# A change to a kernel

A Trainium2 kernel in raw Bass. Each change is traced through the code before it is run; then its result is given, and at the end why.

## The inputs

From the reference program:

~~~python
D_MODEL = 1024
BATCH = 1
SEQ = 512
DEPTH = 1
PLE_DIM = 256
D_FF = 2816
GM_HEADS = 4
GM_HEAD_DIM = 128
GM_WIDTH = GM_HEADS * GM_HEAD_DIM
GM_CHUNK = 128
DN_HEADS = 4
DN_HEAD_DIM = 128
DN_WIDTH = DN_HEADS * DN_HEAD_DIM
DN_CHUNK = 64
N_DIR = 2
CONV_WIDTH = 5
MIX_WIDTH = GM_WIDTH + DN_WIDTH
EPS = 1e-6
SPLITS = (GM_WIDTH, 2 * GM_WIDTH, 2 * GM_WIDTH + 3 * DN_WIDTH, 2 * GM_WIDTH + 4 * DN_WIDTH,
          2 * GM_WIDTH + 4 * DN_WIDTH + N_DIR * DN_HEADS)
IN_COLS = 2 * GM_WIDTH + 4 * DN_WIDTH + 2 * N_DIR * DN_HEADS
kernel_name = 'hybrid_gmlp_gdn_macaron_encoder'
_drawn_inputs = setup_inputs
def setup_inputs(seed: int = 0) -> dict:
    key = jax.random.key(seed)
    ks = jax.random.split(key, 32)
    f32 = jnp.float32
    L = DEPTH
    def nrm(i, shape, scale):
        return jax.random.normal(ks[i], shape, f32) * scale
    def gain(i, shape):
        return 1.0 + nrm(i, shape, 0.05)
    x = nrm(0, (BATCH, SEQ, D_MODEL), 1.0)
    p = nrm(1, (DEPTH, BATCH, SEQ, PLE_DIM), 1.0)
    a_log = jnp.log(jax.random.uniform(ks[13], (L, N_DIR, DN_HEADS), f32, 1.0, 16.0))
    dt = jnp.exp(jax.random.uniform(ks[14], (L, N_DIR, DN_HEADS), f32, math.log(1e-3), math.log(1e-1)))
    dt_bias = dt + jnp.log(-jnp.expm1(-dt))
    return {
        'x': x,
        'p': p,
        'ffn1_norm': gain(2, (L, D_MODEL)),
        'ffn1_w_gate': nrm(3, (L, D_MODEL, D_FF), D_MODEL ** -0.5),
        'ffn1_w_up': nrm(4, (L, D_MODEL, D_FF), D_MODEL ** -0.5),
        'ffn1_w_down': nrm(5, (L, D_FF, D_MODEL), D_FF ** -0.5),
        'mix_norm': gain(6, (L, D_MODEL)),
        'w_in': nrm(7, (L, D_MODEL, IN_COLS), D_MODEL ** -0.5),
        'gm_ln_g': gain(8, (L, GM_HEADS, GM_HEAD_DIM)),
        'gm_ln_b': nrm(9, (L, GM_HEADS, GM_HEAD_DIM), 0.02),
        'gm_ws': nrm(10, (L, GM_HEADS, GM_CHUNK, GM_CHUNK), GM_CHUNK ** -0.5),
        'gm_bs': 1.0 + nrm(11, (L, GM_HEADS, GM_CHUNK), 0.1),
        'dn_conv_w': nrm(12, (L, CONV_WIDTH, 3 * DN_WIDTH), CONV_WIDTH ** -0.5),
        'dn_a_log': a_log,
        'dn_dt_bias': dt_bias,
        'dn_out_norm': gain(15, (L, DN_HEAD_DIM)),
        'w_out': nrm(16, (L, MIX_WIDTH, D_MODEL), MIX_WIDTH ** -0.5),
        'ffn2_norm': gain(17, (L, D_MODEL)),
        'ffn2_w_gate': nrm(18, (L, D_MODEL, D_FF), D_MODEL ** -0.5),
        'ffn2_w_up': nrm(19, (L, D_MODEL, D_FF), D_MODEL ** -0.5),
        'ffn2_w_down': nrm(20, (L, D_FF, D_MODEL), D_FF ** -0.5),
        'ple_proj': nrm(21, (L, PLE_DIM, D_MODEL), PLE_DIM ** -0.5),
        'ple_norm': gain(22, (L, D_MODEL)),
        'ple_gate_norm': gain(23, (L, D_MODEL)),
        'ple_gate_w': nrm(24, (L, D_MODEL, D_MODEL), D_MODEL ** -0.5),
        'ple_gate_b': nrm(25, (L, D_MODEL), 0.02),
        'final_norm': gain(26, (D_MODEL,)),
    }
def setup_inputs(seed=0):
    import zlib
    import numpy as np
    out = dict(_drawn_inputs(seed))
    spreads = {}
    factors = {'gm_ln_g': 3.47,
     'gm_ln_b': 8.0,
     'dn_out_norm': 3.674,
     'ffn2_norm': 3.811,
     'ple_norm': 10.168,
     'ple_gate_norm': 25.493,
     'ple_gate_b': 60.864}
    for name, (base, spread) in spreads.items():
        noise = np.random.default_rng([zlib.crc32(name.encode()), seed]).standard_normal(out[name].shape)
        drawn = base * np.exp(spread * noise) if base else spread * noise
        out[name] = __import__('jax').numpy.asarray(drawn.astype(out[name].dtype))
    for name, factor in factors.items():
        out[name] = (out[name] * factor).astype(out[name].dtype)
    return out
~~~

## The kernel

This version passes the check below. Parts that the changes do not touch are left out, as marked.

~~~python
import concourse.bass as bass
from concourse import mybir
from contextlib import ExitStack
P = 128
D = 1024
KT = D // P
T = 512
TT = T // P
FF = 2816
FP = FF // (2 * P)
HD = 4
NJ = 16
# ... lines 13 to 17 left out
WIN = F1 + 3 * FP
WOUT = WIN + 12
# ... lines 20 to 23 left out
B = 32
NB = P // B
NI = 2 * TT * HD * NB
assert NI == P
def build(nc, io):
# ... lines 29 to 31 left out
    with ctx:
        cursor = [(nc.sbuf_base + 63) // 64 * 64]
        def sb(name, shape, dt=f32, offset=None):
            n = 1 if dt == i8 else 4
            for s in shape[1:]:
                n *= s
            if offset is None:
                offset = cursor[0]
                cursor[0] += (n + 63) // 64 * 64
            return nc.alloc_sbuf_tensor_at(name, shape, dt, offset=offset)
        def sem(name):
            return ctx.enter_context(nc.semaphore(name))
        hT = sb("hT", [P, KT, T])
        x_at = cursor[0]
        xhi = sb("xhi", [P, KT, T], f32r)
        xlo = sb("xlo", [P, KT, T], f32r)
# ... lines 48 to 50 left out
        ident = sb("ident", [P, P])
        ones = sb("ones", [P, P])
        eps = sb("eps", [P, 1])
# ... lines 54 to 58 left out
        ss = sb("ss", [P, 8])
        std = sb("std", [P, 8])
        rstd = sb("rstd", [P, 8])
# ... lines 62 to 64 left out
        rrow = sqsum
# ... lines 66 to 91 left out
        nx_at = cursor[0]
        NTm = sb("NTm", [P, 2, HD, P])
        vn = sb("vn", [P, 2, HD, P])
        svb = sb("svb", [P, 2, T], offset=nx_at + 4096)
# ... lines 96 to 102 stand in the diff
        lrs = sb("lrs", [P, 16], offset=d_at + 5504)
        t_at = cursor[0]
        Tm = sb("Tm", [P, 2, HD, P])
        wsraw = sb("wsraw", [P, HD, P], offset=t_at)
        lng = sb("lng", [P, T], offset=t_at)
        lnb = sb("lnb", [P, T], offset=t_at + 2048)
        wsT = sb("wsT", [P, HD, P])
        xb = sb("xb", [P, 2, TT, HD, B])
        bsb = sb("bsb", [P, T])
        kkd = sb("kkd", [P, TT, HD, B], offset=uT_at)
        gsT = sb("gsT", [32, 2, P], offset=uT_at + 2048)
        Xi = sb("Xi", [P, B, B], offset=oT_at)
        Zi = sb("Zi", [P, B, B], offset=oT_at + 4096)
        prod = sb("prod", [P, 256], offset=zg_at)
# ... lines 117 to 122 left out
        Rm = sb("Rm", [P, 2, 2, HD, P], offset=x_at + 16384)
# ... lines 124 to 126 left out
        vg = sb("vg", [P, TT, T], offset=tmp_at)
# ... lines 128 to 135 left out
        eT = sb("eT", [P, KT, T])
        fbc = sb("fbc", [P, D])
        otile = sb("otile", [P, TT, D])
        fjunk = sb("fjunk", [P, TT, T])
# ... lines 140 to 142 left out
        ps = ctx.enter_context(nc.psum_tensor("ps", [P, 8, T], f32))
# ... lines 144 to 146 left out
        vec_in, bc_in, ab_in, ws_in, p_in, f_in = [sem(s) for s in ("vec_in", "bc_in", "ab_in", "ws_in", "p_in", "f_in")]
        g1_in, g1_tr, g1_done = sem("g1_in"), sem("g1_tr"), sem("g1_done")
        const_step, const_done = sem("const_step"), sem("const_done")
        xtr_done, vtr_done, hx_act, hx_dve, cols_done, ss0_done = [
            sem(s) for s in ("xtr_done", "vtr_done", "hx_act", "hx_dve", "cols_done", "ss0_done")]
        gr_done, silu_done, ur_done, gu_done, guhi_done, gulo_done = [
            sem(s) for s in ("gr_done", "silu_done", "ur_done", "gu_done", "guhi_done", "gulo_done")]
        rr_done, y_used = sem("rr_done"), sem("y_used")
        z_scaled, ab_scaled, pair_scaled = sem("z_scaled"), sem("ab_scaled"), sem("pair_scaled")
        out_done, h_done, sq_done, acc_done = [sem(s) for s in ("out_done", "h_done", "sq_done", "acc_done")]
        stats_done, std_done, rstd_done, rb_done = [sem(s) for s in ("stats_done", "std_done", "rstd_done", "rb_done")]
        xhi_done, x_ready = sem("xhi_done"), sem("x_ready")
# ... lines 159 to 172 stand in the diff
            sem(s) for s in ("grow_done", "kk_done", "kq_done", "dpre_done", "dm_done", "em_done", "pm_done", "nt_done")]
        qd_done, o_tr, o_init = sem("qd_done"), sem("o_transposed"), sem("o_init")
        t_mm, t_copy, w_mm, x_upd, wt_mm, y_upd = [sem(s) for s in ("t_mm", "t_copy", "w_mm", "x_upd", "wt_mm", "y_upd")]
        s_zero, ks_mm, r_done, v_mm, vn_done, vs_done, o_mm, s_mm, s_upd, o_acc = [
# ... lines 177 to 186 stand in the diff
        own = lambda d, b: slice(64 * d + 16 * b, 64 * d + 16 * b + 16)
        ch = lambda jj: jj if jj >= 8 else (jj + 4) % 8
        BANK = [(o + 4) % 8 for o in range(KT)]
        def square_sum(eng, E, og, o):
# ... lines 191 to 193 left out
            E.tensor_tensor(out=sqsum[:], in0=tmp[:, 0, :] if o == 1 else sqsum[:], in1=tmp[:, o % 4, :], op=ALU.add).then_inc(acc_done, 1)
# ... lines 195 to 199 left out
        def _(sp):
# ... lines 201 to 227 left out
            for t in range(TT):
                sp.dma_start(xtok[:, t, :], xv[:, t, :]).then_inc(x_in[t], 16)
# ... lines 230 to 233 left out
            for s, c0 in enumerate((0, 256)):
                load(WIN + 6 + s, (WIN + 6 + s) % 2, wi[:, c0:c0 + 256].rearrange("(k p) n -> p k n", p=P))
            for s in range(2):
                load(WIN + 8 + s, (WIN + 8 + s) % 2, wi[512 * s:512 * (s + 1), 512:1024].rearrange("(k p) n -> p k n", p=P), 512)
            for s, c0 in enumerate((2560, 2816)):
# ... lines 239 to 244 stand in the diff
                load(GATE + s, (GATE + s) % 2, col_pair(io["ple_gate_w"][0], s))
            ov = io["out"][0].rearrange("(t p) n -> p t n", p=P)
            for t in range(TT):
                sp.wait_ge(f_out, t + 1)
                sp.wait_ge(f_half, t + 1)
                sp.dma_start(ov[:, t, :], otile[:, t, :]).then_inc(stored, 16)
            sp.wait_ge(stored, 16 * TT)
        @block.gpsimd
        def _(pool):
# ... lines 254 to 277 left out
            for l in range(2):
                s = B << l
                v = lev[:, l, :, :].rearrange("p d (b e r) -> p d b e r", e=2, r=s)
                for d in range(2):
# ... lines 282 to 284 left out
                    lo = s if d == 0 else 0
                    sel(part, [[-2 * s, P // (2 * s)], [0, s]], -lo, 1, ALU.is_ge, 0.0)
                    sel(part, [[2 * s, P // (2 * s)], [0, s]], lo + s - 1, -1, ALU.is_ge, 0.0)
            pool.wait_ge(const_step, step[0])
            pool.sem_inc(const_done, 1)
            for o in range(1, KT):
                square_sum(pool, nc.gpsimd, 0, o)
# ... lines 292 to 298 stand in the diff
            pool.dma_start(bsb[:], io["gm_bs"].rearrange("a h d -> a (h d)").broadcast_to([P, T])).then_inc(bc_in, 16)
            pool.wait_ge(ws_tr, 1)
            pool.dma_start(lng[:], io["gm_ln_g"].rearrange("a h d -> a (h d)").broadcast_to([P, T])).then_inc(bc_in, 16)
            pool.dma_start(lnb[:], io["gm_ln_b"].rearrange("a h d -> a (h d)").broadcast_to([P, T])).then_inc(bc_in, 16)
            nc.gpsimd.memset(St[:], 0.0).then_inc(s_zero, 1)
            pool.wait_ge(kkd_done, 16)
            pool.dma_start(io["kk_rows"], kkd[:].rearrange("p c h i -> p (c h) i")).then_inc(kk_stored, 16)
            pool.wait_ge(kk_stored, 16)
# ... lines 307 to 340 stand in the diff
                    pool.wait_ge(em_done, it + 1)
                    if pr >= 2:
                        pool.wait_ge(o_mm, it - 3)
# ... lines 344 to 348 left out
            pool.dma_start(fbc[:], io["final_norm"].rearrange("(a n) -> a n", a=1).broadcast_to([P, D])).then_inc(f_in, 16)
        @block.tensor
        def _(pe):
            mm = nc.tensor.matmul
            def three(out, whi_, wlo_, hi_, lo_, start, stop):
                mm(out, whi_, hi_, start=start, stop=False)
                mm(out, whi_, lo_, start=False, stop=False)
                return mm(out, wlo_, hi_, start=False, stop=stop)
# ... lines 357 to 460 left out
            for s in range(6):
# ... lines 462 to 473 left out
                if s == 0:
                    pe.wait_ge(ws_in, 16)
                    for h in range(HD):
# ... lines 477 to 492 stand in the diff
                        if c >= 2:
                            pe.wait_ge(kkd_done, 4 * (c - 1))
                        for h in range(HD):
                            last = mm(ps[:, 5 + c % 2, h * P:(h + 1) * P], kT[:, h, c * P:(c + 1) * P], kT[:, h, c * P:(c + 1) * P], start=True, stop=True)
                        last.then_inc(kkd_mm, 1)
                if s == 4:
# ... lines 499 to 501 left out
                    mm(ps[:, 7, 96:128], ones[:], gg, start=True, stop=True).then_inc(cum_done, 1)
# ... lines 503 to 529 left out
            for s in range(2):
                n = WIN + 10 + s
                pe.wait_ge(lo_done, n + 1)
                pe.wait_ge(ugelu, s + 1)
# ... lines 534 to 540 stand in the diff
            def heads(bank, lhs, rhs_, done, start=True, stop=True):
                for h in range(HD):
                    last = mm(ps[:, bank, h * P:(h + 1) * P], lhs(h), rhs_(h), start=start, stop=stop)
# ... lines 544 to 561 left out
            def kq(pr, x):
                c, tok = toks(pr, x)
                pe.wait_ge(nt_done, 2 * pr + x + 1)
                heads(2 + x, lambda h: kT[:, h, tok], lambda h: qT[:, h, tok], kq_done)
            def transpose_blocks(pr, x):
                pe.wait_ge(r_init, 2 * pr + x + 1)
                pe.wait_ge(em_done, 2 * pr + x + 1)
                for h in range(HD):
                    last = nc.tensor.transpose(ps[:, x, h * P:(h + 1) * P], Rm[:, pr % 2, x, h], ident[:])
                last.then_inc(o_tr, 1)
            def t_step(pr, li, x):
                if li == 0:
                    pe.wait_ge(o_init, 2 * pr + x + 1)
                else:
                    pe.wait_ge(x_upd, 2 * pr + x + 1)
                heads(x, lambda h: NTm[:, x, h], lambda h: X(pr, x)[:, h], t_mm)
            def w_step(pr, x):
                pe.wait_ge(t_copy, 4 * pr + x + 1)
                pe.wait_ge(pm_done, 2 * pr + x + 1)
                heads(2 + x, lambda h: Y(pr, x)[:, h], lambda h: Tm[:, x, h], w_mm)
# ... lines 582 to 588 left out
            def ks_step(pr, x):
                c, tok = toks(pr, x)
                pe.wait_ge(s_upd, 2 * pr - 1 + x) if pr else pe.wait_ge(s_zero, 1)
                heads(6 + x, lambda h: kT[:, h, tok], lambda h: St[:, x, h], ks_mm)
            def v_step(pr, x):
                pe.wait_ge(y_upd, 4 * pr + 3 + x)
                pe.wait_ge(r_done, 2 * pr + x + 1)
                heads(6 + x, lambda h: Y(pr, x)[:, h], lambda h: rhs[:, x, h], v_mm)
            def s_step(pr, x):
                c, tok = toks(pr, x)
                pe.wait_ge(vs_done, 2 * pr + x + 1)
                heads(6 + x, lambda h: ktok[:, c, h], lambda h: vs[:, x, h], s_mm)
            def o_step(pr, x):
                it = 2 * pr + x
# ... lines 603 to 610 left out
            both = (0, 1)
            for pr in range(TT + 1):
                sc, iv = pr - 1, pr < TT
# ... lines 614 to 616 left out
                if iv:
                    for x in both:
                        grow(pr, x)
                    if pr == 0:
# ... lines 621 to 652 stand in the diff
                        wt_step(pr, 0, x)
                    for x in both:
# ... lines 655 to 660 stand in the diff
                for k in range(k0, k1):
                    pe.wait_ge(y_ready, k + 1)
                    for f in range(2):
                        last = three(ps[:, BANK[2 * s + f], :], wcol(whi, n)[:, k, f * P:(f + 1) * P], wcol(wlo, n)[:, k, f * P:(f + 1) * P],
                                     xhi[:, k, :], xlo[:, k, :], k == 0, k == KT - 1)
# ... lines 666 to 741 left out
        def _(act):
# ... lines 743 to 802 left out
            for k in range(2, KT, 2):
                A(hT[:, k, :], ps[:, k, :], ACT.Copy).then_inc(hx_act, 1)
# ... lines 805 to 810 left out
            A(cols[:, 8:109], ps[:, 4, 0:101], ACT.Copy).then_inc(cols_done, 1)
            act.wait_ge(p_tr, 1)
            A(pTf[:], ps[:, 6:8, :], ACT.Copy).then_inc(p_copy, 1)
            ffn(0, F1)
            hi(WIN, WIN % 2)
# ... lines 816 to 821 stand in the diff
            def ktok_evac(jj):
                act.wait_ge(tok_tr, jj + 1)
                A(ktok[:, :, jj, :], ps[:, 5 + jj % 2, :].rearrange("p (c d) -> p c d", c=TT), ACT.Copy).then_inc(ktok_done, 1)
            def kkd_evac(c):
                act.wait_ge(kkd_mm, c + 1)
                for b in range(NB):
                    A(kkd[b * B:(b + 1) * B, c], ps[b * B:(b + 1) * B, 5 + c % 2, :].rearrange("p (h n) -> p h n", h=HD)[:, :, b * B:(b + 1) * B],
                      ACT.Copy).then_inc(kkd_done, 1)
            for s in range(6):
# ... lines 831 to 853 left out
                if s == 3:
                    abv = ps[:, 7, 0:64].rearrange("p (c j) -> p c j", j=16)
# ... lines 856 to 882 left out
            act.wait_ge(zi_dve, 3)
            A(Ei[:], Ei[:], ACT.Exp).then_inc(zi_exp, 1)
            act.wait_ge(kk_stored, 16)
            act.wait_ge(gin_in, 8 * 16)
            act.wait_ge(pair_scaled, 1)
            A(uT[:, 0:2, :], ps[:, 0:2, :], ACT.Gelu_apprx_tanh).then_inc(ugelu, 1)
            hi(WIN + 9, (WIN + 9) % 2)
            act.wait_ge(pair_scaled, 2)
            A(uT[:, 2:4, :], ps[:, 2:4, :], ACT.Gelu_apprx_tanh).then_inc(ugelu, 1)
            hi(WIN + 10, (WIN + 10) % 2)
            act.wait_ge(w_done, WIN + 10)
            act.wait_ge(tok_tr, 8)
# ... lines 895 to 908 stand in the diff
                for x in range(2):
                    it = 2 * pr + x
                    act.wait_ge(dpre_done, it + 1)
                    if pr:
                        act.wait_ge(qd_done, it - 1)
                    A(Em[:, x], ps4(x), ACT.Exp).then_inc(em_done, 1)
                    A(Dm[:, x], Dm[:, x], ACT.Exp).then_inc(dm_done, 1)
            def others(pr):
                for x in range(2):
                    act.wait_ge(o_tr, 2 * pr + x + 1)
                    A(Om[:, pr % 2, x], ps4(x), ACT.Copy).then_inc(o_init, 1)
# ... lines 920 to 926 left out
            def v_evac(pr):
                for x in range(2):
                    c, it = (pr, TT - 1 - pr)[x], 2 * pr + x
# ... lines 930 to 960 left out
            for h in range(HD):
                act.wait_ge(y_step, HD + h + 1)
                A(xhi[:, 4 + h, :], oT[:, h, :], ACT.Copy).then_inc(yhi_done, 1)
# ... lines 964 to 969 left out
            act.wait_ge(p_copy, 1)
            act.wait_ge(w_done, PROJ - 2)
            A(pThi[:], pTf[:], ACT.Copy).then_inc(pt_hi, 1)
            hi(PROJ, PROJ % 2)
            squares(2, G_GATE)
# ... lines 975 to 981 stand in the diff
                    act.wait_ge(e_acc, max(1, o - 4))
                A(tmp[:, o % 4, :], ps[:, BANK[o], :], ACT.Square).then_inc(e_sq, 1)
# ... lines 984 to 986 left out
            A(std[:, 4:8], ps[:, 2, 0:4], ACT.Sqrt, bias=eps[:], scale=1.0 / D).then_inc(e_std, 1)
            rows_copy(3, bank=1)
            hi(GATE + 2, GATE % 2)
            def scale_first(t):
                act.wait_ge(f_rstd, t + 1)
                A(otile[:, t, 0:T], otile[:, t, 0:T], ACT.Copy, scale=rstd[:, t:t + 1]).then_inc(f_out, 1)
            for o in range(KT):
                if o == 2:
                    hi(GATE + 3, (GATE + 1) % 2)
                if o == KT - 1:
# ... lines 997 to 1012 stand in the diff
            scale_first(TT - 1)
        @block.vector
        def _(dve):
            V = nc.vector
            stt = nc.vector.scalar_tensor_tensor
            def lo(n, p):
                dve.wait_ge(hi_done, n + 1)
                V.tensor_tensor(out=wlo[p][:], in0=raw[p][:], in1=whi[p][:].bitcast(f32), op=ALU.subtract).then_inc(lo_done, 1)
# ... lines 1021 to 1077 left out
            for k in range(4, KT):
                x_lo(0, k, G_FFN1)
            lo(F1 + 1, (F1 + 1) % 2)
# ... lines 1081 to 1088 stand in the diff
                dve.wait_ge(w_done, WIN + jj // 2 + 1)
                V.tensor_tensor(out=ps[:, jj % 4, :], in0=ps[:, jj % 4, :], in1=rrow[:], op=ALU.mult).then_inc(z_scaled, 1)
            def pair_scale(b, n, done):
                dve.wait_ge(w_done, n + 1)
                V.tensor_tensor(out=ps[:, b:b + 2, :], in0=ps[:, b:b + 2, :], in1=rrow[:].unsqueeze(1).broadcast_to([P, 2, T]),
                                op=ALU.mult).then_inc(done, 1)
# ... lines 1095 to 1106 left out
            def nkv_evac(jj):
                dve.wait_ge(tok_tr, jj - 3)
                V.tensor_tensor(out=nkv[:, :, jj - 8, :], in0=ps[:, 5 + jj % 2, :].rearrange("p (c d) -> p c d", c=TT),
                                in1=nk[:, (jj - 8) * 4:(jj - 7) * 4].unsqueeze(2).broadcast_to([P, TT, P]), op=ALU.mult).then_inc(nkv_done, 1)
            for s in range(6):
                z_scale(2 * s)
                z_scale(2 * s + 1)
# ... lines 1114 to 1119 stand in the diff
                    stt(out=aa, in0=aa, scalar=0.0, in1=ea, op0=ALU.max, op1=ALU.add).then_inc(gate_dve, 1)
                    V.tensor_scalar(s2, be, 1.0, None, ALU.add).then_inc(gate_dve, 1)
                    dve.wait_ge(gate_dve, 3)
                    V.reciprocal(be, s2).then_inc(gate_dve, 1)
                    for d in range(2):
                        last = stt(out=gg[:, 16 * d:16 * d + 16].rearrange("p (c h) -> p c h", c=TT),
                                   in0=aa.rearrange("p (c j) -> p c j", c=TT)[:, :, 4 * d:4 * d + 4], scalar=-1.0,
                                   in1=bc8[:, 16 + 4 * d:20 + 4 * d].unsqueeze(1).broadcast_to([P, TT, HD]), op0=ALU.mult, op1=ALU.mult)
                    last.then_inc(gate_dve, 1)
                    dve.wait_ge(nk_done, 1)
                    V.reciprocal(rk2, nk).then_inc(rk_step, 1)
                    dve.wait_ge(rk_step, 1)
# ... lines 1132 to 1140 stand in the diff
                if s == 4:
                    dve.wait_ge(cum_done, 1)
                    dve.wait_ge(col_act, 1)
                    V.tensor_copy(Gc, ps[:, 7, 64:96]).then_inc(col_dve, 1)
                    dve.wait_ge(col_dve, 1)
                    V.tensor_tensor(out=egd, in0=ps[:, 7, 96:128], in1=Gc, op=ALU.subtract).then_inc(col_dve, 1)
# ... lines 1147 to 1166 left out
            dve.wait_ge(gin_in, 8 * 16)
            V.tensor_scalar(gi, gi, sgn[:], None, ALU.mult).then_inc(zi_dve, 1)
            dve.wait_ge(zi_dve, 1)
            row = lambda a: a.unsqueeze(2).broadcast_to([P, B, B])
            col = lambda a: a.unsqueeze(1).broadcast_to([P, B, B])
            V.tensor_tensor(out=Ei[:], in0=row(gi), in1=col(gi), op=ALU.subtract).then_inc(zi_dve, 1)
            dve.wait_ge(zi_dve, 2)
            V.tensor_scalar(Ei[:], Ei[:], 0.0, None, ALU.min).then_inc(zi_dve, 1)
# ... lines 1175 to 1188 stand in the diff
                    if m:
                        dve.wait_ge(xi_step, 2 * m)
                    w = prod[:, 0:nr * ncol].rearrange("p (r c) -> p r c", r=nr)
                    V.tensor_tensor(out=w, in0=Zi[:, m + 1:B, m:m + 1].broadcast_to([P, nr, ncol]),
                                    in1=Xi[:, m:m + 1, 0:ncol].broadcast_to([P, nr, ncol]), op=ALU.mult).then_inc(xi_step, 1)
                    dve.wait_ge(xi_step, 2 * m + 1)
                    V.tensor_tensor(out=Xi[:, m + 1:B, 0:ncol], in0=Xi[:, m + 1:B, 0:ncol], in1=w, op=ALU.add).then_inc(
                        xi_step if m < B - 2 else xi_done, 1)
            lo(WIN + 9, (WIN + 9) % 2)
            pair_scale(2, WIN + 7, pair_scaled)
            substitute(0, 10)
            lo(WIN + 10, (WIN + 10) % 2)
# ... lines 1201 to 1214 stand in the diff
            for t in range(TT):
                for h in range(HD):
# ... lines 1217 to 1242 stand in the diff
                if pr:
                    dve.wait_ge(pm_done, it - 1)
                for h in range(HD):
                    last = stt(out=Dm[:, x, h], in0=ps[:, x, h * P:(h + 1) * P], scalar=Gc[:, q + h:q + h + 1], in1=negm[:, x, :],
                               op0=ALU.subtract, op1=ALU.add)
                last.then_inc(dpre_done, 1)
            def nt(pr, x):
                c, it, q = cell(pr, x)
                dve.wait_ge(dm_done, it + 1)
                dve.wait_ge(kk_done, it + 1)
# ... lines 1253 to 1258 left out
            def p_mul(pr, x):
                c, it, q = cell(pr, x)
# ... lines 1261 to 1272 left out
            def r_step(pr, x):
                c, it, q = cell(pr, x)
# ... lines 1275 to 1281 left out
            def vs_step(pr, x):
                c, it, q = cell(pr, x)
# ... lines 1284 to 1288 left out
            def o_out(pr, x):
                c, it, q = cell(pr, x)
# ... lines 1291 to 1297 left out
            def s_update(pr, x):
                c, it, q = cell(pr, x)
# ... lines 1300 to 1304 left out
            def y_lo(h):
                dve.wait_ge(yhi_done, h + 1)
                V.tensor_tensor(out=xlo[:, h, :], in0=uT[:, h, :], in1=xhi[:, h, :].bitcast(f32), op=ALU.subtract).then_inc(y_ready, 1)
            for pr in range(TT + 1):
                sc, iv = pr - 1, pr < TT
# ... lines 1310 to 1312 left out
                if sc >= 0:
                    for x in both:
                        r_step(sc, x)
# ... lines 1316 to 1323 stand in the diff
                if iv:
# ... lines 1325 to 1332 stand in the diff
                    y_lo(0)
                    y_lo(1)
                if sc >= 0:
                    for x in both:
                        o_out(sc, x)
# ... lines 1338 to 1353 stand in the diff
                dve.wait_ge(osq, h + 1)
                V.tensor_tensor(out=oT[:, h, :], in0=oT[:, h, :], in1=zg[:, h, :], op=ALU.mult).then_inc(y_step, 1)
            dve.wait_ge(ost, 1)
            V.tensor_scalar(misc[:, 16:32], misc[:, 16:32], EPS, None, ALU.mult).then_inc(rk_step, 1)
            dve.wait_ge(rk_step, 4)
            stt(out=misc[:, 0:16], in0=ps[:, 0, 0:16], scalar=1.0 / P, in1=misc[:, 16:32], op0=ALU.mult, op1=ALU.add).then_inc(osd, 1)
# ... lines 1360 to 1389 left out
            V.reciprocal(rstd[:, 4:8], std[:, 4:8]).then_inc(e_rstd, 1)
            dve.wait_ge(rr_done, 4)
            def gate_scale(o):
                dve.wait_ge(g_six, 1) if o == 6 else dve.wait_ge(w_done, GATE + o // 2 + 1)
                if o >= 2:
                    dve.wait_ge(ge_done, o - 1)
                V.tensor_tensor(out=sgm[:, o % 2, :], in0=ps[:, BANK[o], :], in1=rrow[:], op=ALU.mult).then_inc(gs_scaled, 1)
            gate_scale(0)
# ... lines 1398 to 1404 stand in the diff
                dve.wait_ge(sg_done, o + 1)
                dve.wait_ge(en_done, 8)
                V.tensor_tensor(out=eT[:, o, :], in0=eT[:, o, :], in1=sgm[:, o % 2, :], op=ALU.mult).then_inc(ge_done, 1)
                dve.wait_ge(ge_done, o + 1)
                V.tensor_tensor(out=hT[:, o, :], in0=hT[:, o, :], in1=eT[:, o, :], op=ALU.add).then_inc(hf_done, 1)
# ... lines 1410 to 1414 left out
                if o == 5:
                    gate_scale(6)
                    dve.wait_ge(f_in, 16)
                    dve.wait_ge(f_first, 1)
# ... lines 1419 to 1425 stand in the diff
                dve.wait_ge(f_std, t + 1)
                V.reciprocal(rstd[:, t:t + 1], std[:, t:t + 1]).then_inc(f_rstd, 1)
                dve.wait_ge(f_rstd, t + 1)
                stt(out=otile[:, t, T:D], in0=ps[:, t, :], scalar=rstd[:, t:t + 1], in1=fbc[:, T:D], op0=ALU.mult, op1=ALU.mult).then_inc(f_half, 1)
# ... lines 1430 to 1432 left out
def kernel(**inputs):
# ... lines 1434 to 1437 left out
    arrays, io = {}, {}
    for name in _INS:
        a = np.ascontiguousarray(inputs[name])
        arrays[f"in_{name}"] = a
        io[name] = nc.dram_tensor(f"in_{name}", a.shape, mybir.dt.from_np(a.dtype), kind="ExternalInput").ap()
    io["out"] = nc.dram_tensor("out_0", (1, T, D), mybir.dt.float32, kind="ExternalOutput").ap()
    io["kk_rows"] = nc.dram_tensor("kk_rows", (P, TT * HD, B), mybir.dt.float32, kind="Internal").ap()
    io["inv_rows"] = nc.dram_tensor("inv_rows", (P, B, B), mybir.dt.float32, kind="Internal").ap()
# ... lines 1446 to 1448 left out
~~~

## The check

Each version is built for the chip and then run in the instruction-level simulator with its race detector on. The run must end, and the outputs must be finite and agree with the reference within bounds. A version can fail by a data race, a semaphore race, a deadlock, NaN or inf, wrong values, a read of memory that it has not written, or a refusal by the build. The simulator fills memory that was never written with NaN and refuses most reads of bytes that still belong to an earlier tile. The race detector takes semaphore waits and drains, with what follows from them, as order. Queue order serves between TensorE's matmuls and transposes, except in the row-tile case below; on another engine it does not order a compute instruction's write after an earlier compute instruction's read, whatever the distance. It also counts as data races, when nothing orders them, two engines on one PSUM bank and 32-partition quadrant, reads included; two matmuls from different row tiles of one tiling mode into one bank and quadrant; and two Pool instructions in which different Q7 cores both read or both write the same 16 partitions, the cores being counted from each operand's start partition. A wait on an engine's compute instruction covers its earlier compute instructions. Most reads of SBUF or PSUM bytes last written under another tensor's name are refused, padding included.

## Change 1, to the kernel above

~~~diff
--- before.py
+++ after.py
@@ -96,7 +96,10 @@
         d_at = cursor[0]
         Dm = sb("Dm", [P, 2, HD, P])
         Em = sb("Em", [P, 2, HD, P])
-        wab = sb("wab", [P, KT * 16], offset=d_at)
+        wab = sb("wab", [P, 240], offset=d_at)
+        wabhi = sb("wabhi", [P, 240], f32r, offset=d_at + 960)
+        wablo = sb("wablo", [P, 240], f32r, offset=d_at + 1920)
+        abT = sb("abT", [16, T], offset=d_at + 2880)
         bns = sb("bns", [P, 16, 6], offset=d_at + 4928)
         mv = sb("mv", [P, 16, 2], offset=d_at + 5312)
         lsd = sb("lsd", [P, 16], offset=d_at + 5440)
@@ -159,14 +162,14 @@
         conv_tap, conv_done, zact_done, zsq_done, qk_stat, tok_tr, ktok_done, nkv_done = [
             sem(s) for s in ("conv_tap", "conv_done", "zact_done", "zsq_done", "qk_stat", "tok_tr", "ktok_done", "nkv_done")]
         nk_done, rk_step = sem("nk_done"), sem("rk_step")
-        ab_mm = sem("ab_mm")
+        wab_hi, wab_step, ab_mm, ab_tr = [sem(s) for s in ("wab_hi", "wab_step", "ab_mm", "ab_tr")]
         gate_act, gate_dve, cum_done, col_act, col_dve = [sem(s) for s in ("gate_act", "gate_dve", "cum_done", "col_act", "col_dve")]
         vgelu, ln_step, ln_sd, ln_done, ws_tr, ws_done, ugelu, sv_done, gm_step, gm_done = [
             sem(s) for s in ("vgelu", "ln_step", "ln_sd", "ln_done", "ws_tr", "ws_done", "ugelu", "sv_done", "gm_step", "gm_done")]
         zg_done = sem("zg_done")
         tap0 = sem("tap0")
-        kkd_mm, kkd_done, gs_tr, gs_done, kin_in, gin_in, zi_dve, zi_exp, xi_init, xi_step, xi_done = [
-            sem(s) for s in ("kkd_mm", "kkd_done", "gs_tr", "gs_done", "kin_in", "gin_in", "zi_dve", "zi_exp", "xi_init", "xi_step", "xi_done")]
+        kkd_mm, kkd_done, gs_tr, gs_done, kin_in, gin_in, zi_dve, zi_exp, xi_step, xi_done = [
+            sem(s) for s in ("kkd_mm", "kkd_done", "gs_tr", "gs_done", "kin_in", "gin_in", "zi_dve", "zi_exp", "xi_step", "xi_done")]
         kk_stored, inv_stored = sem("kk_stored"), sem("inv_stored")
         xb_in, r_zero, r_init = sem("xb_in"), sem("r_zero"), sem("r_init")
         grow_done, kk_done, kq_done, dpre_done, dm_done, em_done, pm_done, nt_done = [
@@ -177,10 +180,10 @@
             sem(s) for s in ("s_zero", "ks_mm", "r_done", "v_mm", "vn_done", "vs_done", "o_mm", "s_mm", "s_upd", "o_acc")]
         osq, ost, osd, oscale, orow, y_step, yhi_done, y_ready = [
             sem(s) for s in ("osq", "ost", "osd", "oscale", "orow", "y_step", "yhi_done", "y_ready")]
-        p_tr, p_copy, pt_hi, pt_lo, e_mm, e_copy, e_sq, e_acc = [
-            sem(s) for s in ("p_tr", "p_copy", "pt_hi", "pt_lo", "e_mm", "e_copy", "e_sq", "e_acc")]
+        p_tr, p_copy, pt_hi, pt_lo, e_mm, e_sq, e_acc = [
+            sem(s) for s in ("p_tr", "p_copy", "pt_hi", "pt_lo", "e_mm", "e_sq", "e_acc")]
         e_stats, e_std, e_rstd, e_rb, en_done, gs_scaled = [sem(s) for s in ("e_stats", "e_std", "e_rstd", "e_rb", "en_done", "gs_scaled")]
-        f_first, g_six, f_mul, f_sq0, f_bias, f_half = [sem(s) for s in ("f_first", "g_six", "f_mul", "f_sq0", "f_bias", "f_half")]
+        f_first, g_six, f_mul, f_bias, f_half = [sem(s) for s in ("f_first", "g_six", "f_mul", "f_bias", "f_half")]
         sg_done, ge_done, hf_done, f_tr, f_ss, f_std, f_rstd, f_out, stored = [
             sem(s) for s in ("sg_done", "ge_done", "hf_done", "f_tr", "f_ss", "f_std", "f_rstd", "f_out", "stored")]
         block = ctx.enter_context(nc.Block())
@@ -239,6 +242,14 @@
                 load(WIN + 10 + s, (WIN + 10 + s) % 2, wi[:, c0:c0 + 256].rearrange("(k p) n -> p k n", p=P))
             for s in range(4):
                 load(WOUT + s, (WOUT + s) % 2, col_pair(io["w_out"][0], s))
+                if s == 1:
+                    sp.wait_ge(xi_done, 1)
+                    sp.dma_start(io["inv_rows"], Xi[:]).then_inc(inv_stored, 16)
+                    sp.wait_ge(inv_stored, 16)
+                    for d in range(2):
+                        for b in range(NB):
+                            sp.dma_start(xb[b * B:(b + 1) * B, d].rearrange("j c h i -> j (c h) i"),
+                                         io["inv_rows"][own(d, b)].rearrange("q j i -> j q i")).then_inc(xb_in, 16)
             ffn(F2, io["ffn2_w_gate"][0], io["ffn2_w_up"][0], io["ffn2_w_down"][0])
             load(PROJ, PROJ % 2, row_pair(io["ple_proj"][0], 0), D)
             for s in range(4):
@@ -292,7 +303,7 @@
             pool.wait_ge(w_done, WIN)
             pool.wait_ge(gulo_done, FP)
             pool.dma_start(wsraw[:], io["gm_ws"][0].rearrange("h i j -> i h j")).then_inc(ws_in, 16)
-            pool.dma_start(wab[:].rearrange("p (k n) -> p k n", n=16),
+            pool.dma_start(wab[:, 0:128].rearrange("p (k n) -> p k n", n=16),
                            io["w_in"][0][:, 3072:3088].rearrange("(k p) n -> p k n", p=P)).then_inc(ab_in, 16)
             pool.dma_start(bc8[:, 0:8], io["dn_dt_bias"].rearrange("a h d -> a (h d)").broadcast_to([P, 8])).then_inc(bc_in, 16)
             pool.dma_start(bc8[:, 8:16], io["dn_a_log"].rearrange("a h d -> a (h d)").broadcast_to([P, 8])).then_inc(bc_in, 16)
@@ -307,34 +318,21 @@
             for d in range(2):
                 for b in range(NB):
                     pool.dma_start(Zi[own(d, b)], io["kk_rows"][b * B:(b + 1) * B].rearrange("j q i -> q j i")).then_inc(kin_in, 16)
-            pool.wait_ge(xi_done, 1)
-            pool.dma_start(io["inv_rows"], Xi[:]).then_inc(inv_stored, 16)
-            pool.wait_ge(inv_stored, 16)
-            for d in range(2):
-                for b in range(NB):
-                    pool.dma_start(xb[b * B:(b + 1) * B, d].rearrange("j c h i -> j (c h) i"),
-                                   io["inv_rows"][own(d, b)].rearrange("q j i -> j q i")).then_inc(xb_in, 16)
             pool.wait_ge(w_done, WOUT)
             pool.wait_ge(zsq_done, 8)
-            def blocks(pr):
+            def zero_blocks(pr):
                 for x in range(2):
-                    c, it = (pr, TT - 1 - pr)[x], 2 * pr + x
-                    if it:
-                        pool.wait_ge(r_init, it)
                     if pr >= 2:
-                        pool.wait_ge(v_mm, it - 3)
+                        pool.wait_ge(v_mm, 2 * pr + x - 3)
                     nc.gpsimd.memset(Rm[:, pr % 2, x], 0.0).then_inc(r_zero, 1)
-                    if pr == 0 and x == 0:
-                        pool.wait_ge(xb_in, 16 * 8)
-                    pool.wait_ge(r_zero, it + 1)
-                    for b in range(NB):
-                        last = nc.gpsimd.tensor_copy(Rm[b * B:(b + 1) * B, pr % 2, x, :, b * B:(b + 1) * B], xb[b * B:(b + 1) * B, x, c])
-                    last.then_inc(r_init, 1)
-            blocks(0)
+            zero_blocks(0)
+            pool.wait_ge(ln_step, 34)
+            nc.gpsimd.tensor_tensor(out=vg[:], in0=vg[:], in1=lng[:].unsqueeze(1).broadcast_to([P, TT, T]), op=ALU.mult).then_inc(ln_step, 1)
+            pool.wait_ge(ln_step, 35)
+            nc.gpsimd.tensor_tensor(out=vg[:], in0=vg[:], in1=lnb[:].unsqueeze(1).broadcast_to([P, TT, T]), op=ALU.add).then_inc(ln_done, 1)
             for pr in range(TT):
                 if pr < TT - 1:
-                    blocks(pr + 1)
-                pool.wait_ge(r_init, min(2 * pr + 4, 8))
+                    zero_blocks(pr + 1)
                 for x in range(2):
                     c = pr if x == 0 else TT - 1 - pr
                     it = 2 * pr + x
@@ -477,16 +475,18 @@
                         last = nc.tensor.transpose(ps[:, 7, h * P:(h + 1) * P], wsraw[:, h], ident[:])
                     last.then_inc(ws_tr, 1)
                 if s == 1:
-                    pe.wait_ge(ab_in, 16)
+                    pe.wait_ge(wab_step, 2)
                     pe.wait_ge(ws_done, 1)
-                    for c in range(TT):
-                        for k in range(KT):
-                            w = wab[:, k * 16:(k + 1) * 16]
-                            mm(ps[:, 7, c * 16:(c + 1) * 16], xhi[:, k, c * P:(c + 1) * P].bitcast(f32), w, start=(k == 0), stop=False)
-                            last = mm(ps[:, 7, c * 16:(c + 1) * 16], xlo[:, k, c * P:(c + 1) * P].bitcast(f32), w, start=False, stop=(k == KT - 1))
+                    for k in range(KT):
+                        last = three(ps[:, 7, :], wabhi[:, k * 16:k * 16 + P], wablo[:, k * 16:k * 16 + P], xhi[:, k, :], xlo[:, k, :], k == 0, k == KT - 1)
                     last.then_inc(ab_mm, 1)
                 if s >= 1:
                     qkv_post(s - 1)
+                if s == 2:
+                    pe.wait_ge(ab_scaled, 1)
+                    for c in range(TT):
+                        last = nc.tensor.transpose(ps[:, 7, c * 16:(c + 1) * 16], abT[:, c * P:(c + 1) * P], ident[0:16, 0:16])
+                    last.then_inc(ab_tr, 1)
                 if s in (3, 4):
                     pe.wait_ge(ktok_done, 4)
                     for c in (2 * s - 6, 2 * s - 5):
@@ -534,7 +534,7 @@
                 col_slot(n, 2 * s, 2 * s + 1)
             def spatial():
                 pe.wait_ge(ln_done, 1)
-                for h in range(HD):
+                for h in (2, 3, 0, 1):
                     for c in range(TT):
                         last = mm(ps[:, 4 + h, c * P:(c + 1) * P], vg[:, c, h * P:(h + 1) * P], wsT[:, h], start=True, stop=True)
                     last.then_inc(sv_done, 1)
@@ -621,32 +621,32 @@
                         pe.wait_ge(zg_done, 2)
                     for x in both:
                         kk(pr, x)
-                if pr == 0:
-                    spatial()
+                if pr == 1:
+                    pe.wait_ge(gm_done, 2)
+                if sc >= 0:
+                    for x in both:
+                        ks_step(sc, x)
+                if iv:
+                    for x in both:
+                        transpose_blocks(pr, x)
+                if sc >= 0:
+                    for x in both:
+                        v_step(sc, x)
+                if iv:
+                    for x in both:
+                        kq(pr, x)
+                    for x in both:
+                        t_step(pr, 0, x)
+                if 0 <= sc < TT - 1:
+                    for x in both:
+                        s_step(sc, x)
+                if iv:
+                    for x in both:
+                        w_step(pr, x)
                 if pr == 1:
                     pe.wait_ge(gm_done, 4)
                 if sc >= 0:
                     for x in both:
-                        ks_step(sc, x)
-                if iv:
-                    for x in both:
-                        transpose_blocks(pr, x)
-                if sc >= 0:
-                    for x in both:
-                        v_step(sc, x)
-                if iv:
-                    for x in both:
-                        kq(pr, x)
-                    for x in both:
-                        t_step(pr, 0, x)
-                if 0 <= sc < TT - 1:
-                    for x in both:
-                        s_step(sc, x)
-                if iv:
-                    for x in both:
-                        w_step(pr, x)
-                if sc >= 0:
-                    for x in both:
                         o_step(sc, x)
                 if iv:
                     for x in both:
@@ -655,6 +655,8 @@
                         t_step(pr, 1, x)
                     for x in both:
                         wt_step(pr, 1, x)
+                if pr == 0:
+                    spatial()
             def out_part(s, k0, k1):
                 n = WOUT + s
                 pe.wait_ge(lo_done, n + 1)
@@ -816,6 +818,9 @@
             squares(0, G_MIX)
             hi(WIN + 1, (WIN + 1) % 2)
             norm_std(1)
+            act.wait_ge(ab_in, 16)
+            act.wait_ge(wab_step, 1)
+            A(wabhi[:], wab[:], ACT.Copy).then_inc(wab_hi, 1)
             act.wait_ge(ws_tr, 1)
             A(wsT[:], ps[:, 7, :].rearrange("p (h n) -> p h n", h=HD), ACT.Copy).then_inc(ws_done, 1)
             rows_copy(1)
@@ -895,14 +900,14 @@
             hi(WIN + 11, (WIN + 11) % 2)
             for t in range(TT):
                 A(vg[:, t, :], ps[:, 4 + t, :], ACT.Gelu_apprx_tanh, scale=rstd[:, t:t + 1]).then_inc(vgelu, 1)
-            act.wait_ge(ln_step, 17)
-            A(lsd[:], mv[:, :, 1], ACT.Sqrt, bias=eps[:]).then_inc(ln_sd, 1)
             hi(WOUT, WOUT % 2)
             act.wait_ge(xi_done, 1)
             act.wait_ge(pair_scaled, 3)
             A(zg[:, 0:2, :], ps[:, 0:2, :], ACT.Silu).then_inc(zg_done, 1)
             act.wait_ge(pair_scaled, 4)
             A(zg[:, 2:4, :], ps[:, 2:4, :], ACT.Silu).then_inc(zg_done, 1)
+            act.wait_ge(ln_step, 17)
+            A(lsd[:], mv[:, :, 1], ACT.Sqrt, bias=eps[:]).then_inc(ln_sd, 1)
             def ps4(b):
                 return ps[:, b, :].rearrange("p (h n) -> p h n", h=HD)
             def decays(pr):
@@ -975,7 +980,7 @@
             hi(GATE, GATE % 2)
             for o in range(KT):
                 act.wait_ge(e_mm, o + 1) if o < KT - 1 else act.wait_ge(w_done, PROJ + 1)
-                A(eT[:, o, :], ps[:, BANK[o], :], ACT.Copy).then_inc(e_copy, 1)
+                A(eT[:, o, :], ps[:, BANK[o], :], ACT.Copy)
                 if o < 4:
                     act.wait_ge(acc_done, 18 + o)
                 else:
@@ -997,16 +1002,15 @@
                     act.wait_ge(f_first, 1)
                     for t in range(TT):
                         act.wait_ge(f_mul, t + 1)
-                        A(fjunk[:, t, :], ps[:, 4 + t, :], ACT.Square, accum_out=ss[:, t:t + 1]).then_inc(f_sq0, 1)
+                        A(fjunk[:, t, :], ps[:, 4 + t, :], ACT.Square, accum_out=ss[:, t:t + 1]).then_inc(f_ss, 1)
                 act.wait_ge(gs_scaled, o + 1)
                 A(sgm[:, o % 2, :], sgm[:, o % 2, :], ACT.Sigmoid, bias=cols[:, B_GATE + o:B_GATE + o + 1]).then_inc(sg_done, 1)
             act.wait_ge(f_bias, 1)
             A(std[:, 4:8], fb[:], ACT.Sqrt)
             for t in range(TT):
                 act.wait_ge(f_tr, t + 1)
-                act.wait_ge(f_sq0, t + 1)
                 A(fjunk[:, t, :], ps[:, t, :], ACT.Square, accum_out=ss[:, 4 + t:5 + t]).then_inc(f_ss, 1)
-                act.wait_ge(f_ss, t + 1)
+                act.wait_ge(f_ss, TT + t + 1)
                 A(std[:, t:t + 1], ss[:, 4 + t:5 + t], ACT.Sqrt, bias=fb[:, t:t + 1], scale=1.0 / D).then_inc(f_std, 1)
                 if t:
                     scale_first(t - 1)
@@ -1081,8 +1085,11 @@
             ffn(0, F1)
             dve.wait_ge(cols_done, 1)
             residual(0, WIN - 1, 0.5, G_MIX)
+            V.memset(wab[:, 128:240], 0.0).then_inc(wab_step, 1)
             lo(WIN + 1, (WIN + 1) % 2)
             row_scale(1)
+            dve.wait_ge(wab_hi, 1)
+            V.tensor_tensor(out=wablo[:], in0=wab[:], in1=wabhi[:].bitcast(f32), op=ALU.subtract).then_inc(wab_step, 1)
             dve.wait_ge(rr_done, 2)
             taps = [0]
             def z_scale(jj):
@@ -1114,6 +1121,9 @@
                 conv(2 * s)
                 lo(WIN + s + 2, (WIN + s) % 2)
                 conv(2 * s + 1)
+                if s == 1:
+                    dve.wait_ge(ab_mm, 1)
+                    V.tensor_tensor(out=abT[:], in0=ps[0:16, 7, :], in1=rrow[0:16, :], op=ALU.mult).then_inc(ab_scaled, 1)
                 if s == 3:
                     abv = ps[:, 7, 0:64].rearrange("p (c j) -> p c j", j=16)
                     dve.wait_ge(gate_act, 5)
@@ -1132,9 +1142,7 @@
                     V.tensor_tensor(out=rk2, in0=rk2, in1=rk2, op=ALU.mult).then_inc(rk_step, 1)
                 if s == 2:
                     abv = ps[:, 7, 0:64].rearrange("p (c j) -> p c j", j=16)
-                    dve.wait_ge(ab_mm, 1)
-                    V.tensor_tensor(out=abv, in0=abv, in1=rstd[:, 0:4].unsqueeze(2).broadcast_to([P, TT, 16]), op=ALU.mult).then_inc(ab_scaled, 1)
-                    dve.wait_ge(ab_scaled, 1)
+                    dve.wait_ge(ab_tr, 1)
                     dve.wait_ge(bc_in, 80)
                     V.tensor_tensor(out=aa.rearrange("p (c j) -> p c j", j=8), in0=abv[:, :, 0:8],
                                     in1=bc8[:, 0:8].unsqueeze(1).broadcast_to([P, TT, 8]), op=ALU.add).then_inc(gate_dve, 1)
@@ -1175,14 +1183,12 @@
             dve.wait_ge(kin_in, 8 * 16)
             V.tensor_tensor(out=Zi[0:64], in0=Zi[0:64], in1=col(si)[0:64], op=ALU.mult)
             V.tensor_tensor(out=Zi[64:P], in0=Zi[64:P], in1=row(si)[64:P], op=ALU.mult).then_inc(zi_dve, 1)
-            V.memset(Xi[:], 0.0).then_inc(xi_init, 1)
-            dve.wait_ge(xi_init, 1)
-            V.memset(Xi[:].rearrange("p r c -> p (r c)")[:, 0:B * B:B + 1], 1.0).then_inc(xi_init, 1)
+            V.memset(Xi[:], 0.0).then_inc(zi_dve, 1)
+            dve.wait_ge(zi_dve, 5)
+            V.memset(Xi[:].rearrange("p r c -> p (r c)")[:, 0:B * B:B + 1], 1.0).then_inc(zi_dve, 1)
             dve.wait_ge(zi_exp, 1)
-            dve.wait_ge(zi_dve, 4)
             V.tensor_tensor(out=Zi[:], in0=Zi[:], in1=Ei[:], op=ALU.mult).then_inc(zi_dve, 1)
-            dve.wait_ge(zi_dve, 5)
-            dve.wait_ge(xi_init, 2)
+            dve.wait_ge(zi_dve, 7)
             def substitute(m0, m1):
                 for m in range(m0, m1):
                     nr, ncol = B - 1 - m, m + 1
@@ -1201,14 +1207,17 @@
             substitute(10, 22)
             lo(WIN + 11, (WIN + 11) % 2)
             substitute(22, B - 1)
+            pair_scale(0, WIN + 10, pair_scaled)
             dve.wait_ge(vgelu, 4)
             for t in range(TT):
                 for h in range(HD):
                     V.bn_stats(bns[:, t * 4 + h, :], vg[:, t, h * P:(h + 1) * P]).then_inc(ln_step, 1)
+            pair_scale(2, WIN + 11, pair_scaled)
             dve.wait_ge(ln_step, 16)
             for q in range(16):
                 last = V.bn_aggr(mv[:, q, :], bns[:, q, :])
             last.then_inc(ln_step, 1)
+            lo(WOUT, WOUT % 2)
             dve.wait_ge(ln_sd, 1)
             V.reciprocal(lrs[:], lsd[:]).then_inc(ln_step, 1)
             dve.wait_ge(ln_step, 18)
@@ -1217,26 +1226,27 @@
                     q = t * 4 + h
                     V.tensor_scalar(vg[:, t, h * P:(h + 1) * P], vg[:, t, h * P:(h + 1) * P], mv[:, q, 0:1], lrs[:, q:q + 1],
                                     ALU.subtract, ALU.mult).then_inc(ln_step, 1)
-            pair_scale(0, WIN + 10, pair_scaled)
-            dve.wait_ge(ln_step, 34)
-            V.tensor_tensor(out=vg[:], in0=vg[:], in1=lng[:].unsqueeze(1).broadcast_to([P, TT, T]), op=ALU.mult).then_inc(ln_step, 1)
-            pair_scale(2, WIN + 11, pair_scaled)
-            dve.wait_ge(ln_step, 35)
-            V.tensor_tensor(out=vg[:], in0=vg[:], in1=lnb[:].unsqueeze(1).broadcast_to([P, TT, T]), op=ALU.add).then_inc(ln_done, 1)
-            lo(WOUT, WOUT % 2)
             def gmlp_out(h):
-                dve.wait_ge(sv_done, h + 1)
-                if h >= 2:
-                    dve.wait_ge(gm_done, h - 1)
+                i = (h + 2) % 4
+                dve.wait_ge(sv_done, i + 1)
+                if i >= 2:
+                    dve.wait_ge(gm_done, i - 1)
                 V.tensor_tensor(out=svb[:, h % 2, :].rearrange("p (c i) -> p c i", c=TT), in0=ps[:, 4 + h, :].rearrange("p (c i) -> p c i", c=TT),
                                 in1=bsb[:, h * P:(h + 1) * P].unsqueeze(1).broadcast_to([P, TT, P]), op=ALU.add).then_inc(gm_step, 1)
-                dve.wait_ge(gm_step, h + 1)
+                dve.wait_ge(gm_step, i + 1)
                 V.tensor_tensor(out=uT[:, h, :], in0=uT[:, h, :], in1=svb[:, h % 2, :], op=ALU.mult).then_inc(gm_done, 1)
             ps4 = lambda b: ps[:, b, :].rearrange("p (h n) -> p h n", h=HD)
             both = (0, 1)
             def cell(pr, x):
                 c = (pr, TT - 1 - pr)[x]
                 return c, 2 * pr + x, x * 16 + c * 4
+            def init_blocks(pr, x):
+                c, it, q = cell(pr, x)
+                dve.wait_ge(r_zero, it + 1)
+                dve.wait_ge(xb_in, 16 * 2 * NB)
+                for b in range(NB):
+                    last = V.tensor_copy(Rm[b * B:(b + 1) * B, pr % 2, x, :, b * B:(b + 1) * B], xb[b * B:(b + 1) * B, x, c])
+                last.then_inc(r_init, 1)
             def decay_args(pr, x):
                 c, it, q = cell(pr, x)
                 dve.wait_ge(grow_done, it + 1)
@@ -1316,8 +1326,8 @@
                 if iv:
                     for x in both:
                         nt(pr, x)
-                    if pr == 0:
-                        lo(WOUT + 1, (WOUT + 1) % 2)
+                    for x in both:
+                        init_blocks(pr, x)
                 if sc >= 0:
                     for x in both:
                         vs_step(sc, x)
@@ -1325,8 +1335,6 @@
                     for x in both:
                         p_mul(pr, x)
                 if iv:
-                    if pr == 0:
-                        gmlp_out(0)
                     for x in both:
                         x_update(pr, x)
                 if sc == TT - 1:
@@ -1338,16 +1346,14 @@
                         if sc < TT - 1:
                             s_update(sc, x)
                 if iv:
-                    if pr == 0:
-                        gmlp_out(1)
                     for x in both:
                         y_update(pr, 0, x)
-                    if pr == 0:
-                        gmlp_out(2)
                     for x in both:
                         y_update(pr, 1, x)
                     if pr == 0:
-                        gmlp_out(3)
+                        lo(WOUT + 1, (WOUT + 1) % 2)
+                        for h in (2, 3, 0, 1):
+                            gmlp_out(h)
             y_lo(2)
             y_lo(3)
             for h in range(HD):
@@ -1398,7 +1404,7 @@
             gate_scale(1)
             lo(GATE + 2, GATE % 2)
             dve.wait_ge(e_rb, 1)
-            dve.wait_ge(e_copy, 8)
+            dve.wait_ge(e_sq, 8)
             for o in range(KT):
                 stt(out=eT[:, o, :], in0=eT[:, o, :], scalar=cols[:, G_PLE + o:G_PLE + o + 1], in1=ps[:, 3, :], op0=ALU.mult, op1=ALU.mult).then_inc(en_done, 1)
             for o in range(KT):
@@ -1419,7 +1425,7 @@
                     for t in range(TT):
                         V.tensor_tensor(out=otile[:, t, 0:T], in0=ps[:, 4 + t, :], in1=fbc[:, 0:T], op=ALU.mult).then_inc(f_mul, 1)
                 if o == 6:
-                    dve.wait_ge(f_sq0, 4)
+                    dve.wait_ge(f_ss, TT)
                     V.tensor_scalar(fb[:], ss[:, 0:4], 1.0 / D, EPS, ALU.mult, ALU.add).then_inc(f_bias, 1)
                     gate_scale(7)
             for t in range(TT):
~~~

### Trace

1. Hunks in order.
 - SBUF: `wab` grows to [P,240]; `wabhi`, `wablo`, `abT` are new at d_at+960, +1920, +2880.
 - Semaphores: `wab_hi`, `wab_step`, `ab_tr` are new; `xi_init`, `e_copy`, `f_sq0` are gone.
 - SP: takes the `inv_rows` store and `xb` loads, after `load(WOUT + 1)`.
 - Pool: the wab DMA targets columns 0:128; the block copies go; `zero_blocks` and two `vg` tensor_tensors using `lng`/`lnb` come in.
 - PE: ab matmuls fill bank 7 as `three(...)`; abT transposes at s == 2; spatial order 2,3,0,1, moved to the end of pr 0; gm_done waits are split 2 and 4.
 - ACT: wabhi copy; the Sqrt into `lsd` moves after the zg Silus; eT copy has no increment; `f_ss` replaces `f_sq0`.
 - DVE: wab memset, wablo, abT; zi_dve counts; earlier pair_scale and lo(WOUT); `init_blocks`; gmlp_out at the end of pr 0; waits on e_sq and f_ss.

2. New layout: 240*4 = 960 bytes gives 0..960, 960..1920, 1920..2880; abT takes 2048, ending at 4928, where `bns` starts. Slice k = 7 is 112:240, inside. Who writes 128:240? `V.memset(wab[:, 128:240], 0.0)`, wab_step 1; columns 0:128 come from the DMA, ab_in 16. ACT waits for both before wabhi; DVE waits wab_hi, so wablo is covered transitively; PE waits `wab_step, 2`. Every byte has a writer under its own name.

3. Ab values: lhsT [128,128], rhs [128,512], output 512 fp32 columns, one bank. Rows 0..15 at step k use wab columns 16k..16k+15, the right ones; other rows are finite and unread. DVE multiplies `ps[0:16, 7, :]` by `rrow[0:16, :]` after ab_mm, having waited rr_done 2. PE waits ab_scaled before transposing abT [16,128] with `ident[0:16, 0:16]` to [128,16] per chunk. DVE gate math waits `ab_tr`. Can it deadlock? ACT needs only ab_in and wab_step 1, and DVE gives the latter before it waits for wab_hi. The chain runs forward.

4. Dm and Em overlay this area. Dm is written by DVE after its ab_tr wait, so PE reads of wabhi, wablo and abT are finished. Em is written by ACT after dpre_done. lsd/lrs reads on DVE also precede dpre. Ordered.

5. zi_dve: 3 before, 4 from Zi, 5 from Xi memset, 6 diagonal, 7 Zi times Ei. `wait_ge(zi_dve, 5)` covers the Xi write and the earlier Zi writes; 7 guards substitute. ACT's wait for 3 is reached before these. Counts agree.

6. inv/xb on SP: xi_done, store, wait 16, then 8 loads giving 128 on xb_in. DVE waits `16 * 2 * NB` = 128. Does load(WOUT + 1) need something later than xi_done? Its buffer predecessor WIN+11 has its lo before substitute(22), which precedes xi_done. No cycle appears.

7. init_blocks: r_zero counts it+1 (1, 2 at pr 0; 8 at the end), one writer, Pool. For pr >= 2 zeroing waits v_mm 2pr+x-3: pr 2 x 0 waits 1. PE reads after r_init, now from DVE. Sound on printed lines.

8. Layernorm move. Pool waits `ln_step, 34`: 16 + 1 + 1 + 16 = 34, right. Do lng/lnb's DMAs have a wait? DVE waited `bc_in, 80` = five DMAs before producing ln_step, so Pool inherits it. In place, 35 separates the two Pool ops. Both operands are in SBUF. vg is correctly produced before `ln_done`.

9. Who overwrites lng/lnb afterwards? `lng` is at t_at and `lnb` at t_at + 2048, exactly over `Tm = sb("Tm", [P, 2, HD, P])`, 4096 bytes: Tm[:,0] over lng, Tm[:,1] over lnb. w_step reads `Tm[:, x, h]` after `t_copy`, 4*pr + x + 1, so Tm is filled at pr 0 from t_step's bank x, between t_mm and w_mm. In the old code `spatial()` with `pe.wait_ge(ln_done, 1)` sat ahead of transpose_blocks and t_step at pr 0; every t_mm followed ln_done, so the Tm write followed the last lnb read.

10. Is that order kept? PE at pr 0 now runs grow, kk, transpose_blocks, kq, t_step, w_step, then the second level, and only then spatial. t_step waits `o_init`, 1; that needs o_tr, which needs r_init 1 and em_done 1. r_init needs r_zero 1, issued by zero_blocks(0) before Pool's vg operations, and xb_in from SP. em_done needs dpre_done from DVE, which does not wait on ln_done. kq needs nt_done, from dm_done and kk_done. ACT's own earlier waits include ln_step 17, pair_scaled and xi_done.

11. Does Pool's later work close it? qd_done comes after the vg ops, but decays waits it only `if pr`, and the printed o_step use is in pr 1. r_zero 3 is wanted only by pr 1. Thus no printed path leads from Pool's reads of lng/lnb to the first Tm write. The t_copy writer's body is left out (ACT's 920 to 926); the old PE order made a separate wait there unnecessary. The Trainium skill's overview says the engines run in parallel and synchronize only through semaphores. Pool's two 2048-element operations give ample overlap; the detector needs none in fact.

12. gmlp and banks: heads 2,3 use banks 6,7, so gm_done 2 frees ks_step, and 4 frees o_step. i = 0..3 indexes sv_done, gm_step, gm_done consistently; svb slot h%2 reuse waits gm_done i-1. svb over vn: v_evac at pr 1 needs v_mm, which needs r_done, on DVE after gmlp_out. Closed.

13. pair_scale and Sqrt: ACT's Silus need pair_scaled 3 and 4, both now before DVE's wait for ln_sd; ln_step 17 precedes it too. No cycle.

14. Tail: e_sq 8 follows all eT copies on ACT and covers them. f_ss is raised only by ACT: 4, then TT+t+1. fjunk reuse is ordered through f_bias, which DVE raises after f_ss 4. Closed.

15. Weighing: values, memory names and counts hold up. The one open fault is the first Tm write at pr 0 against Pool's reads of lng and lnb, unordered on every schedule as far as printed lines go. Forecast: a data race in SBUF at t_at; a pass would require an order from omitted lines, such as a wait in the omitted t_copy body. Forecast: a data race in SBUF at t_at; a pass would require a wait in the omitted t_copy body.

Verdict before the run: it fails with a data race (chance of passing: 17 in 100).

### Result

The version failed with a data race.

~~~text
RaceCondition: Single-core race (core 0)
WRITE(Tm_101) without proper synchronization with prior op READ(lng_103) which is Pool instruction #58, but this WRITE is only synchronized with Pool instructions through #57.
Prior Instruction I-423 :  PL TensorTensor wait:S[ln_step]>=34 out=[dt.float32@vg_121_set:[[2048, 128], [1, 2048]]] in=[dt.float32@vg_121_set:[[2048, 128], [1, 2048]], dt.float32@lng_103_set:[[512, 128], [0, 4], [1, 512]]] op=AluOpType.mult  update:S[ln_step]++1
Current Instruction I-3973 : ACT Activation wait:S[t_mm]>=1 out=[dt.float32@Tm_101_set:[[1024, 128], [1, 512]]] in=[dt.float32@ps_set:[[4096, 128], [1, 512]], 0, 1, 0] func=ActivationFunctionType.Copy  update:S[t_copy]++1
~~~

## Trying a fix

Steps 9 to 11 found it: the ACT copy I-3973, waiting only `t_mm` 1, overwrites `lng` as `Tm` while Pool #58 may still read it. `lnb` is exposed likewise. The first `t_step` needs `ln_done` 1; the copy's own lines are unprinted.

~~~diff
--- before.py
+++ after.py
@@ -573,4 +573,6 @@
                 if li == 0:
                     pe.wait_ge(o_init, 2 * pr + x + 1)
+                    if pr == 0:
+                        pe.wait_ge(ln_done, 1)
                 else:
                     pe.wait_ge(x_upd, 2 * pr + x + 1)
~~~

`ln_done` rises on the second Pool operation and covers the first, so both reads precede every `t_mm` and hence both `Tm` halves. No cycle shows: Pool needs `ln_step` 34, which DVE reaches before its `pr` loop, and `zero_blocks(0)` comes earlier. No count or space changes, and `spatial` stays late. The remaining risk is a hidden second race, such as an unprinted tensor laid over `vg`, now that `spatial` reads it later. Chance of passing: 80 in 100.

The patched version passed the check.

The run confirms that `ln_done` 1 before the first `t_step` closes the race and brings no deadlock; the patched version was not run on a chip. The patch cures the fault. It orders slightly more than needed: the matmuls of `t_step` touch neither row, so their overlap with Pool's two operations is given up. The late `spatial()` and Pool's work stay. A wait at the copy itself would be narrower, but its lines are left out.

## Why change 1 failed

The deciding rule is in the check: between two engines, only semaphore waits and drains, with what follows from them, give order. Before the change, PE's wait in `spatial()` stood ahead of `t_step` and protected the overlay as a side effect, with no wait written for it.

On a chip the gains could be overwritten before Pool reads them: the Trainium skill's overview calls unsynced concurrent access to the same memory a real hazard. The failing version was not run on one.

The trace in hindsight. The forecast was right. Steps 9 to 11 decided it: the overlay of `lng` and `lnb` on `Tm`, the old `ln_done` order, and the missing path from Pool's reads to the first `Tm` write. Step 11's "qd_done comes after the vg ops" and its `o_step` remark rest on bodies that are left out, as do step 12's claims on `v_evac` and on the banks of `o_step`, and step 6's reading of `load`. The message settles the doubt in step 15, "a wait in the omitted t_copy body": no such wait orders the write. The pass of the patched version supports steps 12 to 14, where no second fault showed. Recounts agree: 16 + 1 + 1 + 16 = 34, five `bc_in` DMAs give 80, eight `xb_in` loads give 128, and `abT` ends at 4928.

To carry over. When instructions that carry a wait are moved later, or an operation moves to another engine, list every buffer overlaid on the operands and check that each later writer still follows the last read through a semaphore wait or a drain, or through what follows from them.
